# A change to a kernel

A Trainium2 kernel in raw Bass. Each change is traced through the code before it is run; then its result is given, and at the end why.

## The inputs

From the reference program:

~~~python
D_MODEL = 1024
BATCH = 1
SEQ = 512
DEPTH = 1
HEAD_DIM = 64
DIFF_HEADS = 4
DIFF_VDIM = 2 * HEAD_DIM
DIFF_WIDTH = DIFF_HEADS * DIFF_VDIM
DIL_HEADS = 4
DIL_WIDTH = DIL_HEADS * HEAD_DIM
DIL_WINDOWS = (128, 512, 2048)
DIL_DILATIONS = (1, 4, 16)
DIL_NKEYS = DIL_WINDOWS[0] // DIL_DILATIONS[0] + 1
MEM_HEADS = 4
MEM_WIDTH = MEM_HEADS * HEAD_DIM
N_MEM = 256
D_MIX = DIFF_WIDTH + DIL_WIDTH + MEM_WIDTH
C_DIFF_Q = 0
C_DIFF_K = C_DIFF_Q + DIFF_WIDTH
C_DIFF_V = C_DIFF_K + DIFF_WIDTH
C_DIL_Q = C_DIFF_V + DIFF_WIDTH
C_DIL_K = C_DIL_Q + DIL_WIDTH
C_DIL_V = C_DIL_K + DIL_WIDTH
C_MEM_Q = C_DIL_V + DIL_WIDTH
D_IN = C_MEM_Q + MEM_WIDTH
Q_BLOCK = 128
DIL_Q_BLOCK = 64
N_EXPERTS = 32
TOP_K = 4
D_FF = D_MODEL
SWIGLU_ALPHA = 1.702
SWIGLU_LIMIT = 7.0
MOE_BLOCK = 256
NORM_EPS = 1e-5
kernel_name = "hymba_diff_dilated_mem_moe_block"
_drawn_inputs = setup_inputs
def setup_inputs(seed: int = 0) -> dict:
    key = jax.random.key(seed)
    ks = jax.random.split(key, 18)
    f32 = jnp.float32
    def nrm(k, shape, scale):
        return jax.random.normal(k, shape, f32) * scale
    return {
        "x": nrm(ks[0], (BATCH, SEQ, D_MODEL), 1.0),
        "mem": nrm(ks[1], (BATCH, N_MEM, D_MODEL), 1.0),
        "attn_norm_g": 1.0 + nrm(ks[2], (DEPTH, D_MODEL), 0.02),
        "mem_norm_g": 1.0 + nrm(ks[3], (DEPTH, D_MODEL), 0.02),
        "w_in": nrm(ks[4], (DEPTH, D_MODEL, D_IN), D_MODEL ** -0.5),
        "diff_lambda_qk": nrm(ks[5], (DEPTH, 4, HEAD_DIM), 0.1),
        "diff_subln_g": 1.0 + nrm(ks[6], (DEPTH, DIFF_VDIM), 0.02),
        "w_mem_kv": nrm(ks[7], (DEPTH, D_MODEL, 2 * MEM_WIDTH), D_MODEL ** -0.5),
        "w_out": nrm(ks[8], (DEPTH, D_MIX, D_MODEL), D_MIX ** -0.5),
        "ffn_norm_g": 1.0 + nrm(ks[9], (DEPTH, D_MODEL), 0.02),
        "w_router": nrm(ks[10], (DEPTH, D_MODEL, N_EXPERTS), D_MODEL ** -0.5),
        "b_router": nrm(ks[11], (DEPTH, N_EXPERTS), 0.01),
        "w_gate_up": nrm(ks[12], (DEPTH, N_EXPERTS, D_MODEL, 2 * D_FF), D_MODEL ** -0.5),
        "b_gate_up": nrm(ks[13], (DEPTH, N_EXPERTS, 2 * D_FF), 0.01),
        "w_down": nrm(ks[14], (DEPTH, N_EXPERTS, D_FF, D_MODEL), D_FF ** -0.5),
        "b_down": nrm(ks[15], (DEPTH, N_EXPERTS, D_MODEL), 0.01),
        "final_norm_g": 1.0 + nrm(ks[16], (D_MODEL,), 0.02),
    }
def setup_inputs(seed=0):
    import zlib
    import numpy as np
    out = dict(_drawn_inputs(seed))
    spreads = {}
    factors = {'mem_norm_g': 6.366,
     'b_gate_up': 23.871,
     'b_down': 27.567,
     'final_norm_g': 8.171,
     'diff_lambda_qk': 3.029,
     'diff_subln_g': 6.07,
     'ffn_norm_g': 3.053,
     'b_router': 4.22}
    for name, (base, spread) in spreads.items():
        noise = np.random.default_rng([zlib.crc32(name.encode()), seed]).standard_normal(out[name].shape)
        drawn = base * np.exp(spread * noise) if base else spread * noise
        out[name] = __import__('jax').numpy.asarray(drawn.astype(out[name].dtype))
    for name, factor in factors.items():
        out[name] = (out[name] * factor).astype(out[name].dtype)
    return out
~~~

## The kernel

This version passes the check below. Parts that the changes do not touch are left out, as marked.

~~~python
import math
from contextlib import ExitStack
import numpy as np
import concourse.bass as bass
from concourse import mybir
F32 = mybir.dt.float32
F32R = mybir.dt.float32r
I32 = mybir.dt.int32
U32 = mybir.dt.uint32
ALU = mybir.AluOpType
ACT = mybir.ActivationFunctionType
AX_X = mybir.AxisListType.X
P = 128
D = 1024
KT = D // P
# ... lines 16 to 18 left out
DH = 64
HEADS = 4
DIL = ((128, 1), (512, 4), (2048, 16))
E = 32
TOPK = 4
# ... lines 24 to 29 stand in the diff
NEG = -1e30
UC = 512
HALF = KT // 2 * UC
PHASE_A_UNITS = 8
MAX_BLOCKS = 48
MAX_LOOPS = 46
# ... lines 36 to 75 left out
def hymba_layer(nc, x, mem, attn_norm_g, mem_norm_g, w_in, diff_lambda_qk, diff_subln_g, w_mem_kv,
# ... lines 77 to 87 left out
    gu_dram = w_gate_up[0].rearrange("e (k p) n -> e p k n", p=P)
    dn_dram = w_down[0].rearrange("e (k p) n -> e p k n", p=P)
    with ExitStack() as ctx:
        def sb(name, shape, dt):
            return ctx.enter_context(nc.sbuf_tensor(name, shape, dt))
        def sem(name):
            return ctx.enter_context(nc.semaphore(name))
        raw = sb("raw", [P, 6, HALF], F32)
        w_hi = sb("w_hi", [P, 4, HALF], F32R)
        w_lo = sb("w_lo", [P, 4, HALF], F32R)
        R = sb("turned", [P, 2 * KT * S], F32R)
        F = sb("arena", [P, 15360], F32)
        cst = sb("cst", [P, N_CONST], F32)
        gains = sb("gains", [P, 3 * KT + 1], F32)
# ... lines 102 to 108 stand in the diff
        iota = cst[:, C_IOTA:C_IOTA + P]
        g_attn, g_mem, g_ffn = (gains[:, i * KT:(i + 1) * KT] for i in range(3))
# ... lines 111 to 113 left out
        xr = F[:, 0:4096].rearrange("p (t d) -> p t d", t=NT)
# ... lines 115 to 121 left out
        mem_k = F[:, 8704:9216].rearrange("p (t n) -> p t n", t=2)
        pos = F[:, 9216:13312].rearrange("p (h u) -> p h u", h=8)
        probs = F[:, 13312:15360].rearrange("p (i j s) -> p i j s", i=2, j=2)
        diff_v = raw[:, 4, :].rearrange("p (t n) -> p t n", t=NT)
        pt = raw[:, 5, 0:1024].rearrange("p (i s) -> p i s", i=2)
# ... lines 127 to 132 stand in the diff
            at[0] += n
            assert at[0] <= 12288
            return F[:, at[0] - n:at[0]]
# ... lines 136 to 163 left out
        exp_i = tabs[:, 6, :].bitcast(I32)
        loops_i = tabs[:, 7, 0:1].bitcast(I32)
        idx_gather = F[:, 15000:15001].bitcast(I32)
        idx_scatter = F[:, 15001:15002].bitcast(I32)
        bias_in = F[0:2 * E, 0:3 * FF]
# ... lines 169 to 176 stand in the diff
        bias = R[:, 4 * D:7 * D]
        pick = R[:, 7 * D:7 * D + P]
        pick_y = R[:, 7 * D + P:7 * D + 2 * P]
        gains_turned, gains_ready = sem("gains_turned"), sem("gains_ready")
        const_in, gains_in, mem_in, x_in, pos_in, lam_in_s = (
            sem(n) for n in ("const_in", "gains_in", "mem_in", "x_in", "pos_in", "lam_in_s"))
        raw_in = [sem(f"raw_in{i}") for i in range(6)]
        hi_ready, lo_ready, half_used = sem("hi_ready"), sem("lo_ready"), sem("half_used")
        dve_seq = sem("dve_seq")
        squares = sem("squares")
        normed = sem("normed")
        turn_in, turn_hi, turn_lo = sem("turn_in"), sem("turn_hi"), sem("turn_lo")
        proj_in, proj_out = sem("proj_in"), sem("proj_out")
        lam_dots, lam_exp, lam_ready = sem("lam_dots"), sem("lam_exp"), sem("lam_ready")
        sc_ready, max_done, exp_done, prob_ready = (
            sem(n) for n in ("sc_ready", "max_done", "exp_done", "prob_ready"))
        pt_in, pt_out, mix_lo, pv_done, out_done = (
# ... lines 194 to 200 stand in the diff
        chosen_ready, rank_in, hot_ready, tab_in, tab_ready = (
            sem(n) for n in ("chosen_ready", "rank_in", "hot_ready", "tab_in", "tab_ready"))
        bias_in_s, bias_ready = sem("bias_in_s"), sem("bias_ready")
        idx_ready, h_in, y_sent, x1_sent = (sem(n) for n in ("idx_ready", "h_in", "y_sent", "x1_sent"))
# ... lines 205 to 212 stand in the diff
        tasks = attention_tasks()
        real = {t: i for i, t in enumerate(t for t in tasks if t and t[0] != "mix")}
# ... lines 215 to 229 left out
        TILES = [(0, MEM, True, 0, 0), (0, MEM, True, P, 0), (0, MEM, False, MEM, 0), (0, MEM, False, MEM, P)]
# ... lines 231 to 236 left out
        TILES = [t + (all(other[0] != t[0] for other in TILES[n + 1:]),) for n, t in enumerate(TILES)]
# ... lines 238 to 249 left out
        def wait_tile(eng, n):
            if TILES[n][5]:
# ... lines 252 to 261 stand in the diff
            sp.dma_start(mr, mem_rows).then_inc(mem_in, 16)
            sp.dma_start(cst[:, :], const).then_inc(const_in, 16)
            for i, g in enumerate((attn_norm_g, mem_norm_g, ffn_norm_g)):
                sp.dma_start(gain_rows[i * KT:(i + 1) * KT, :], g.rearrange("o (k p) -> (o k) p", p=P)).then_inc(gains_in, 16)
            sp.dma_start(gain_rows[3 * KT:, :], diff_subln_g).then_inc(gains_in, 16)
            def first_phase(half):
                u, k0 = half // 2, half % 2 * (KT // 2)
                sp.dma_start(raw[:, half % 4, :].rearrange("p (k n) -> p k n", k=KT // 2),
                             phase_a[u][:, k0:k0 + KT // 2, :]).then_inc(raw_in[half % 4], 16)
            first_phase(0)
            first_phase(1)
            sp.dma_start(xr, x_rows).then_inc(x_in, 16)
            for half in range(2, 2 * PHASE_A_UNITS):
                if half >= 4:
                    sp.wait_ge(lo_ready, half - 3)
                first_phase(half)
                if half == 3:
# ... lines 279 to 332 stand in the diff
            for t in range(NT):
                sp.wait_ge(fin_out, t + 1)
                sp.dma_start(out_rows[:, t, :], xr[:, t, :]).then_inc(out_sent, 16)
            sp.wait_ge(rows_out, 16 * NT)
            sp.wait_ge(out_sent, 16 * NT)
        @block.gpsimd
        def _(pool):
            pool.dma_start(lam_in, diff_lambda_qk.to_broadcast([P, 4, DH])).then_inc(lam_in_s, 16)
# ... lines 341 to 346 stand in the diff
            for i in range(2):
                pool.dma_start(F[i * E:(i + 1) * E, 0:2 * FF], b_gate_up[0]).then_inc(bias_in_s, 16)
                pool.dma_start(F[i * E:(i + 1) * E, 2 * FF:3 * FF], b_down[0]).then_inc(bias_in_s, 16)
            pool.wait_ge(tab_ready, 1)
            pool.wait_ge(rows_out, 16 * NT)
            pool.dma_start(g_final, final_norm_g.unsqueeze(0).to_broadcast([P, D])).then_inc(gf_in, 16)
            loops = pool.value_load(loops_i[0:1, :], min_val=E - 1, max_val=MAX_LOOPS)
            def gather(column, n):
                n = n if isinstance(n, int) else pool.snap(n)
                pool.tensor_copy(idx_gather, tok_i[:, column]).then_inc(idx_ready, 1)
                pool.wait_ge(idx_ready, n)
                pool.sem_inc(gather_go, 1)
# ... lines 359 to 367 stand in the diff
                pool.tensor_copy(idx_scatter, sum_row_i[:, bass.ds(b, 1)]).then_inc(idx_ready, 1)
                pool.wait_ge(idx_ready, copied)
                pool.wait_ge(y_free, rows)
# ... lines 371 to 381 stand in the diff
        @block.scalar
        def _(a):
            def hi(half, slot, raw_ap, raw_sem, value):
                a.wait_ge(raw_sem, value)
                if not isinstance(half, int) or half >= 4:
                    a.wait_ge(half_used, half - 3)
# ... lines 388 to 398 stand in the diff
            a.wait_ge(mem_in, 16)
            for t in range(2):
# ... lines 401 to 406 left out
            for k in range(KT):
                a.wait_ge(turn_in, k + 1)
                a.activation(act_hi[:, k, 0:MEM], psum[k][:, 0:MEM], ACT.Copy,
                             scale=g_mem[:, k:k + 1]).then_inc(turn_hi, 1)
# ... lines 411 to 439 left out
            for i in range(STEPS):
# ... lines 441 to 460 left out
                if is_real(t):
# ... lines 462 to 465 left out
                    if t[0] == "mem":
                        if r >= 2:
                            a.wait_ge(pt_in, turned_index(r - 2) + 1)
                        a.activation(probs[:, r % 2, 0, 0:n], psum[2 * (r % 2)][:, 0:n], ACT.Exp,
                                     bias=st[:, 2:3], scale=SCALE, accum_out=st[:, 4:5]).then_inc(exp_done, 1)
                    else:
                        branches = 2 if t[0] == "diff" else 1
                        for j in range(branches):
                            ins = a.activation(probs[:, r % 2, j, 0:n], probs[:, r % 2, j, 0:n], ACT.Exp,
                                               bias=st[:, 2 + j:3 + j], accum_out=st[:, 4 + j:5 + j])
# ... lines 476 to 480 left out
            for t in range(NT):
                for q in range(2):
                    i = 2 * t + q
                    a.wait_ge(ht_in, i + 1)
                    if t >= 2:
# ... lines 486 to 510 stand in the diff
                a.wait_ge(y_sent, sent)
                for c in range(2):
                    ins = a.activation(y_row[:, c * 512:(c + 1) * 512], psum[4 + c][:, :], ACT.Copy,
                                       scale=gate_t[:, column])
                ins.then_inc(y_free, 1)
            a.wait_ge(tab_ready, 1)
            a.sem_inc(y_free, 1)
# ... lines 518 to 586 stand in the diff
                mean_square(xr[:, t, :], t)
        @block.vector
        def _(v):
            seq = [0]
            def link(ins):
                seq[0] += 1
                ins.then_inc(dve_seq, 1)
                v.wait_ge(dve_seq, seq[0])
            def rsqrt(n):
# ... lines 596 to 599 left out
                for _ in range(3):
                    link(v.scalar_tensor_tensor(out=t1, in0=y, scalar=-0.5, in1=y, op0=ALU.mult, op1=ALU.mult))
                    link(v.tensor_tensor(t2, t1, ms, ALU.mult))
                    link(v.scalar_tensor_tensor(out=y, in0=t2, scalar=1.5, in1=y, op0=ALU.add, op1=ALU.mult))
            def lo(half, slot, raw_ap):
                v.wait_ge(hi_ready, half + 1)
                v.tensor_tensor(w_lo[:, slot, :], raw_ap, w_hi[:, slot, :].bitcast(F32),
# ... lines 607 to 615 stand in the diff
            v.wait_ge(gains_ready, 1)
            v.wait_ge(squares, 2)
            rsqrt(2)
            for t in range(2):
                v.tensor_scalar(mr[:, t, :], mr[:, t, :], nrm[:, 1, t:t + 1], None, ALU.mult).then_inc(normed, 1)
# ... lines 621 to 724 left out
            for i in range(ALL_STEPS):
# ... lines 726 to 731 left out
                if task(i - LAG_V) is not None:
                    finish(task(i - LAG_V))
# ... lines 734 to 751 stand in the diff
                                 top_f[:, :, 0:TOPK].unsqueeze(3).to_broadcast([P, NT, TOPK, E]), ALU.is_equal))
            link(v.tensor_tensor(chosen, picked[:, :, 0, :], picked[:, :, 1, :], ALU.add))
# ... lines 754 to 760 stand in the diff
            for j in (2, 3):
                link(v.scalar_tensor_tensor(out=n_blk, in0=count, scalar=float(P * j), in1=n_blk,
                                            op0=ALU.is_gt, op1=ALU.add))
# ... lines 764 to 795 left out
            pairs = NT * TOPK
# ... lines 797 to 805 left out
            for i in range(4):
                v.tensor_tensor(lane_hot[:, 4 * i:4 * i + 4, :], iota.unsqueeze(1).to_broadcast([P, 4, P]),
                                loc_f[:, 4 * i:4 * i + 4].unsqueeze(2).to_broadcast([P, 4, P]),
                                ALU.is_equal).then_inc(hot_ready, 1)
# ... lines 810 to 815 stand in the diff
            v.wait_ge(tab_in, 1)
            link(v.tensor_copy(tok_f, psum[1][:, 0:MAX_BLOCKS]))
            link(v.tensor_copy(gate_t, psum[1][:, MAX_BLOCKS:2 * MAX_BLOCKS]))
            link(v.tensor_scalar(idle_f, tok_f, 0.0, cst[:, C_IDLE:C_IDLE + 1], ALU.is_equal, ALU.mult))
            link(v.scalar_tensor_tensor(out=tok_f, in0=tok_f, scalar=-1.0, in1=idle_f, op0=ALU.add, op1=ALU.add))
            link(v.tensor_copy(sum_row_i, tok_f))
            link(v.tensor_scalar(tok_f, tok_f, float(S - 1), None, ALU.min))
            v.tensor_copy(tok_i, tok_f).then_inc(tab_ready, 1)
# ... lines 824 to 835 stand in the diff
                                ha[:, 4 * q:4 * q + 4, :].bitcast(F32), ALU.subtract).then_inc(alo_ready, 1)
# ... lines 837 to 938 stand in the diff
            for t in range(NT):
                v.scalar_tensor_tensor(out=xr[:, t, :], in0=xr[:, t, :], scalar=nrm[:, 1, t:t + 1], in1=g_final,
                                       op0=ALU.mult, op1=ALU.mult).then_inc(fin_out, 1)
        @block.tensor
        def _(pe):
            def three(bank, a, b, first=False, last=False):
                pe.matmul(bank, a[0], b[0], start=first, stop=False)
                pe.matmul(bank, a[0], b[1], start=False, stop=False)
                return pe.matmul(bank, a[1], b[0], start=False, stop=last)
            def w_part(slot, c0, c1):
                return w_hi[:, slot, c0:c1], w_lo[:, slot, c0:c1]
            def project(n, part=None):
                u, width, turned_out, c0, s0, is_last = TILES[n]
                bank = psum[proj_bank(n)][:, 0:width]
                for k in range(KT) if part is None else range(part * (KT // 2), (part + 1) * (KT // 2)):
                    half = 2 * u + k // 4
                    at0 = k % 4 * UC + c0
# ... lines 956 to 1065 left out
                                        start=kb == 0, stop=kb == nb - 1)
                    ins.then_inc(pv_done, 1)
# ... lines 1068 to 1074 stand in the diff
                    i = 2 * t + q
                    if i >= 4:
# ... lines 1077 to 1086 left out
            for t in range(NT):
                bank = psum[0][:, t * E:(t + 1) * E]
# ... lines 1089 to 1094 left out
            for i in range(NT * TOPK):
                if i % 4 == 0:
                    pe.wait_ge(hot_ready, i // 4 + 1)
                ins = pe.matmul(psum[1][:, 0:2 * MAX_BLOCKS], lane_hot[:, i, :],
# ... lines 1099 to 1136 stand in the diff
                pe.wait_ge(pick_y_ready, b + 1)
                for c in range(2):
# ... lines 1139 to 1188 stand in the diff
    import concourse.bacc as bacc
    from concourse.bass_utils import run_bass_kernel_spmd
# ... lines 1191 to 1202 left out
~~~

## The check

Each version is built for the chip and then run in the instruction-level simulator with its race detector on. The run must end, and the outputs must be finite and agree with the reference within bounds. A version can fail by a data race, a semaphore race, a deadlock, NaN or inf, wrong values, a read of memory that it has not written, or a refusal by the build. The simulator fills memory that was never written with NaN and refuses most reads of bytes that still belong to an earlier tile.

## Change 1, to the kernel above

~~~diff
--- before.py
+++ after.py
@@ -24,6 +24,7 @@
 FF = 1024
 LIMIT = 7.0
 ALPHA = 1.702
+SIG_LIMIT = 1.0 / (1.0 + math.exp(-ALPHA * LIMIT))
 EPS = 1e-5
 LAM_INIT = 0.8 - 0.6 * math.exp(-0.3 * 0)
 SCALE = DH ** -0.5
@@ -102,7 +103,9 @@
         stat = sb("stat", [P, 8, 8], F32)
         nrm = sb("nrm", [P, 4, 16], F32)
         lamw = sb("lamw", [P, 8], F32)
-        psum = [ctx.enter_context(nc.psum_tensor(f"bank{i}", [P, 512], F32)) for i in range(8)]
+        gu_psum = ctx.enter_context(nc.psum_tensor("gu_bank", [P, 4 * 512], F32))
+        psum = [gu_psum[:, i * 512:(i + 1) * 512] for i in range(4)]
+        psum += [ctx.enter_context(nc.psum_tensor(f"bank{i}", [P, 512], F32))[:, :] for i in range(4, 8)]
         ident = cst[:, C_IDENT:C_IDENT + P]
         tri = cst[:, C_TRI:C_TRI + P]
         ones = cst[:, C_ONES:C_ONES + P]
@@ -127,6 +130,7 @@
         mix = raw[:, 5, 1024:2048].rearrange("p (i n) -> p i n", i=2)
         xn = F[:, 4096:8192].rearrange("p (t d) -> p t d", t=NT)
         hT = F[:, 8192:10240].rearrange("p (i k s) -> p i k s", i=2, k=KT)
+        g_row = F[:, 12288:13312]
         w_rt = F[:, 10240:10496].rearrange("p (k e) -> p k e", k=KT)
         at = [10496]
         def small(n):
@@ -169,8 +173,7 @@
         h_row = F[:, 4096:5120]
         act = F[:, 5120:6144]
         y_row = F[:, 6144:7168]
-        gate_c, up_c, prod_c, sig_c = (F[:, 7168 + 512 * i:7680 + 512 * i].rearrange("p (i n) -> p i n", i=2)
-                                       for i in range(4))
+        up_t, sig_t = F[:, 7168:8192], F[:, 8192:9216]
         g_final = F[:, 9728:10752]
         hx, lx = (R[:, i * D:(i + 1) * D].rearrange("p (k s) -> p k s", k=KT) for i in (0, 1))
         ha, la = (R[:, i * D:(i + 1) * D].rearrange("p (k s) -> p k s", k=KT) for i in (2, 3))
@@ -194,7 +197,7 @@
             sem(n) for n in ("pt_in", "pt_out", "mix_lo", "pv_done", "out_done"))
         x_again, wo_done, x1_ready = sem("x_again"), sem("wo_done"), sem("x1_ready")
         rows_out = sem("rows_out")
-        router_in, router_g = sem("router_in"), sem("router_g")
+        router_in, g_row_in = sem("router_in"), sem("g_row_in")
         ht_in, ht_out, lg_in, lg_out = sem("ht_in"), sem("ht_out"), sem("lg_in"), sem("lg_out")
         top_ready, gates_e = sem("top_ready"), sem("gates_e")
         gather_go, scatter_go = sem("gather_go"), sem("scatter_go")
@@ -205,8 +208,8 @@
         xtp_done, xhi_ready, xlo_ready = sem("xtp_done"), sem("xhi_ready"), sem("xlo_ready")
         atp_done, ahi_ready, alo_ready = sem("atp_done"), sem("ahi_ready"), sem("alo_ready")
         pick_ready, pick_y_ready, ybias_done = sem("pick_ready"), sem("pick_y_ready"), sem("ybias_done")
-        gu_done, gu_free, gate_ready, sig_ready, prod_ready, act_ready = (
-            sem(n) for n in ("gu_done", "gu_free", "gate_ready", "sig_ready", "prod_ready", "act_ready"))
+        gu_done, up_ready, prod_ready, sig_ready, act_ready = (
+            sem(n) for n in ("gu_done", "up_ready", "prod_ready", "sig_ready", "act_ready"))
         y_free = sem("y_free")
         gf_in, fin_in, fin_out = sem("gf_in"), [sem(f"fin_in{t}") for t in range(NT)], sem("fin_out")
         out_sent = sem("out_sent")
@@ -252,10 +255,9 @@
                 eng.wait_ge(half_used, 2 * TILES[n][0] + 2)
             else:
                 eng.wait_ge(proj_in, sum(not t[5] for t in TILES[:n + 1]))
-        def raw_slot(m, h):
-            return (2 * m + h) % 6
-        def raw_value(m, h):
-            return 16 * ((4 if raw_slot(m, h) < 4 else 0) + (2 * m + h) // 6 + 1)
+        GU, DN = KT, KT // 2
+        def raw_value(i):
+            return 16 * ((4 if i % 6 < 4 else 0) + i // 6 + 1)
         block = ctx.enter_context(nc.Block())
         @block.sync
         def _(sp):
@@ -279,54 +281,42 @@
                     sp.dma_start(pos, postab.rearrange("h p u -> p h u")).then_inc(pos_in, 16)
             sp.wait_ge(pt_in, turned[("mix", 0, NT - 1)] + 1)
             sp.dma_start(xr, x_rows).then_inc(x_again, 16)
-            def gate_up(e, c, m, b=None):
-                for h in range(2):
-                    if b is not None or 2 * m + h >= 6:
-                        sp.wait_ge(lo_ready, 11 + 2 * m + h if b is None else b * 12 + (11 + 2 * m + h))
-                    sp.dma_start(raw[:, raw_slot(m, h), :].rearrange("p (k n) -> p k n", k=KT // 2),
-                                 gu_dram[bass.ds(e, 1), :, h * (KT // 2):(h + 1) * (KT // 2), c * UC:(c + 1) * UC]
-                                 .rearrange("e p k n -> p (e k) n")).then_inc(raw_in[raw_slot(m, h)], 16)
-            def down(e, c, m, b=None):
-                for h in range(2):
-                    sp.wait_ge(lo_ready, 11 + 2 * m + h if b is None else b * 12 + (11 + 2 * m + h))
-                    k0 = c * (KT // 2) + h * (KT // 4)
-                    sp.dma_start(raw[:, raw_slot(m, h), :].rearrange("p (k n) -> p k n", k=KT // 4),
-                                 dn_dram[bass.ds(e, 1), :, k0:k0 + KT // 4, :]
-                                 .rearrange("e p k n -> p (e k) n")).then_inc(raw_in[raw_slot(m, h)], 16)
-            sp.wait_ge(lo_ready, 14)
-            gate_up(0, 0, 0)
-            sp.wait_ge(lo_ready, 16)
-            gate_up(0, 1, 1)
+            def gate_up(e, k, i, free=None):
+                if free is not None:
+                    sp.wait_ge(lo_ready, free)
+                sp.dma_start(raw[:, i % 6, :].rearrange("p (e n) -> p e n", e=1),
+                             gu_dram[bass.ds(e, 1), :, k, :]
+                             .rearrange("e p n -> p e n")).then_inc(raw_in[i % 6], 16)
+            def down(e, j, i, free):
+                sp.wait_ge(lo_ready, free)
+                sp.dma_start(raw[:, i % 6, :].rearrange("p (k n) -> p k n", k=2),
+                             dn_dram[bass.ds(e, 1), :, 2 * j:2 * j + 2, :]
+                             .rearrange("e p k n -> p (e k) n")).then_inc(raw_in[i % 6], 16)
+            for k in range(4):
+                gate_up(0, k, k, 13 + k)
             sp.wait_ge(mix_lo, 2 * NT)
             sp.wait_ge(pv_done, NR)
-            gate_up(0, 2, 2)
+            gate_up(0, 4, 4)
+            gate_up(0, 5, 5)
             sp.wait_ge(wo_done, 2 * NT)
             sp.dma_start(sum_dram[0:S, :].rearrange("(t p) d -> p t d", p=P), xr).then_inc(x1_sent, 16)
             for t in range(NT):
                 sp.wait_ge(normed, 6 + t + 1)
                 sp.dma_start(h_dram[t * P:(t + 1) * P, :], xn[:, t, :]).then_inc(rows_out, 16)
-            gate_up(0, 3, 3)
+            gate_up(0, 6, 6, 17)
+            gate_up(0, 7, 7, 18)
             sp.wait_ge(tab_ready, 1)
             loops = sp.value_load(loops_i[0:1, :], min_val=E - 1, max_val=MAX_LOOPS)
-            gate_up(sp.value_load(exp_i[0:1, 1:2], min_val=0, max_val=E - 1), 0, 4)
-            down(0, 0, 5)
-            with sp.Fori(1, loops) as b:
-                before, e, after = (sp.value_load(exp_i[0:1, bass.ds(b + i, 1)], min_val=0, max_val=E - 1)
-                                    for i in (-1, 0, 1))
-                gate_up(e, 1, 0, b)
-                gate_up(e, 2, 1, b)
-                gate_up(e, 3, 2, b)
-                down(before, 1, 3, b)
-                gate_up(after, 0, 4, b)
-                down(e, 0, 5, b)
-            before = sp.value_load(exp_i[0:1, bass.ds(loops - 1, 1)], min_val=0, max_val=E - 1)
+            with sp.Fori(1, loops + 1) as b:
+                before, e = (sp.value_load(exp_i[0:1, bass.ds(b + i, 1)], min_val=0, max_val=E - 1)
+                             for i in (-1, 0))
+                for k in range(GU):
+                    gate_up(e, k, GU + k, b * 12 + (7 + k))
+                for j in range(DN):
+                    down(before, j, 2 * GU + j, b * 12 + (7 + GU + j))
             e = sp.value_load(exp_i[0:1, bass.ds(loops, 1)], min_val=0, max_val=E - 1)
-            gate_up(e, 1, 0, loops)
-            gate_up(e, 2, 1, loops)
-            gate_up(e, 3, 2, loops)
-            down(before, 1, 3, loops)
-            down(e, 0, 4, loops)
-            down(e, 1, 5, loops)
+            for j in range(DN):
+                down(e, j, GU + j, loops * 12 + (19 + j))
             sp.wait_ge(y_sent, loops * 16 + 32)
             for t in range(NT):
                 sp.dma_start(xr[:, t, :], sum_dram[t * P:(t + 1) * P, :]).then_inc(fin_in[t], 16)
@@ -341,6 +331,7 @@
             pool.wait_ge(exp_done, NR)
             pool.dma_start(w_rt, w_router[0].rearrange("(k p) e -> p k e", p=P)).then_inc(router_in, 16)
             pool.dma_start(br_row, b_router).then_inc(router_in, 16)
+            pool.dma_start(g_row, ffn_norm_g.to_broadcast([P, D])).then_inc(g_row_in, 16)
             pool.wait_ge(normed, 6 + NT)
             pool.wait_ge(x1_sent, 16)
             pool.dma_start(sum_dram[S:ROWS, :], xn[:, 0, :]).then_inc(y_sent, 16)
@@ -359,9 +350,8 @@
                 pool.indirect_dma_start(h_row, None, h_dram,
                                         bass.IndirectOffsetOnAxis(idx_gather, 0)).then_inc(h_in, 16)
             gather(slice(0, 1), 1)
-            for b in (0, 1):
-                pool.wait_ge(xtp_done, b + 1)
-                gather(slice(b + 1, b + 2), b + 2)
+            pool.wait_ge(xtp_done, 1)
+            gather(slice(1, 2), 2)
             def scatter(b, n_idx):
                 copied, rows, sent = pool.snap(n_idx), pool.snap(b + 2), pool.snap(b * 16 + 16)
                 pool.wait_ge(y_sent, sent)
@@ -371,11 +361,10 @@
                 pool.sem_inc(scatter_go, 1)
                 pool.indirect_dma_start(sum_dram, bass.IndirectOffsetOnAxis(idx_scatter, 0),
                                         y_row, None, compute_op=ALU.add).then_inc(y_sent, 16)
-            with pool.Fori(1, loops) as b:
-                pool.wait_ge(xtp_done, b + 2)
-                gather(bass.ds(b + 2, 1), b * 2 + 2)
-                scatter(b - 1, b * 2 + 3)
-            scatter(loops - 1, loops * 2 + 2)
+            with pool.Fori(1, loops + 1) as b:
+                pool.wait_ge(xtp_done, b + 1)
+                gather(bass.ds(b + 1, 1), b * 2 + 1)
+                scatter(b - 1, b * 2 + 2)
             scatter(loops, loops * 2 + 3)
             pool.wait_ge(y_sent, loops * 16 + 32)
             pool.wait_ge(h_in, loops * 16 + 32)
@@ -388,11 +377,10 @@
                 a.activation(w_hi[:, slot, :], raw_ap, ACT.Copy).then_inc(hi_ready, 1)
             def hi_a(half):
                 hi(half, half % 4, raw[:, half % 4, :], raw_in[half % 4], 16 * (half // 4 + 1))
-            def hi_m(m, h, b=None):
-                half = 16 + 2 * m + h
-                value = raw_value(m, h)
-                hi(half if b is None else b * 12 + half, half % 4, raw[:, raw_slot(m, h), :],
-                   raw_in[raw_slot(m, h)], value if b is None else b * 32 + value)
+            def hi_m(i, b=None):
+                half, value = 16 + i, raw_value(i)
+                hi(half if b is None else (b - 1) * 12 + half, half % 4, raw[:, i % 6, :],
+                   raw_in[i % 6], value if b is None else (b - 1) * 32 + value)
             def mean_square(src, col):
                 a.activation(junk, src, ACT.Square, scale=1.0 / math.sqrt(D),
                              accum_out=nrm[:, 0, col:col + 1]).then_inc(squares, 1)
@@ -486,25 +474,22 @@
                         a.wait_ge(lg_in, t - 1)
                     a.activation(hT[:, t % 2, 4 * q:4 * q + 4, :],
                                  psum[i % 4][:, :].rearrange("p (k s) -> p k s", k=4), ACT.Copy).then_inc(ht_out, 1)
-                hi_m(t // 2, t % 2)
+                hi_m(t)
             a.wait_ge(top_ready, 1)
             for t in range(NT):
                 a.activation(gate_e[:, t, :], top[:, t, 0:TOPK], ACT.Exp, bias=ntop[:, t:t + 1],
                              accum_out=gate_s[:, t:t + 1]).then_inc(gates_e, 1)
             def turn_x(q, n):
                 a.wait_ge(xtp_done, n)
-                bank = psum[6 + q][:, :].rearrange("p (k s) -> p k s", k=4)
-                for k in range(4):
-                    ins = a.activation(hx[:, 4 * q + k, :], bank[:, k, :], ACT.Copy,
-                                       scale=g_ffn[:, 4 * q + k:4 * q + k + 1])
-                ins.then_inc(xhi_ready, 1)
+                a.activation(hx[:, 4 * q:4 * q + 4, :],
+                             psum[6 + q][:, :].rearrange("p (k s) -> p k s", k=4), ACT.Copy).then_inc(xhi_ready, 1)
             def turn_act(q, n):
                 a.wait_ge(atp_done, n)
                 a.activation(ha[:, 4 * q:4 * q + 4, :],
                              psum[6 + q][:, :].rearrange("p (k s) -> p k s", k=4), ACT.Copy).then_inc(ahi_ready, 1)
-            def sigmoid(c, n):
-                a.wait_ge(gate_ready, n)
-                a.activation(sig_c[:, c % 2, :], gate_c[:, c % 2, :], ACT.Sigmoid,
+            def sigmoid(n):
+                a.wait_ge(prod_ready, n)
+                a.activation(sig_t, gu_psum[:, :].rearrange("p (i two) -> p two i", two=2)[:, 0, :], ACT.Sigmoid,
                              scale=ALPHA).then_inc(sig_ready, 1)
             def y_out(used, column, sent):
                 a.wait_ge(half_used, used)
@@ -518,69 +503,31 @@
             loops = a.value_load(loops_i[0:1, :], min_val=E - 1, max_val=MAX_LOOPS)
             turn_x(0, 1)
             turn_x(1, 1)
-            hi_m(2, 0)
-            hi_m(2, 1)
-            hi_m(3, 0)
-            sigmoid(0, 1)
-            hi_m(3, 1)
-            hi_m(4, 0)
-            sigmoid(1, 2)
-            hi_m(4, 1)
-            sigmoid(2, 3)
-            a.wait_ge(half_used, 16 + 2 * 3 + 1)
+            for i in range(4, GU):
+                hi_m(i)
+            for i in range(GU, GU + 3):
+                hi_m(i)
+            sigmoid(1)
             turn_x(0, 2)
-            a.wait_ge(half_used, 16 + 2 * 3 + 2)
             turn_x(1, 2)
-            sigmoid(3, 4)
-            hi_m(5, 0)
-            turn_act(0, 1)
-            hi_m(5, 1)
-            with a.Fori(1, loops) as b:
-                hi_m(0, 0, b)
-                turn_act(1, b * 2)
-                sigmoid(0, b * 4 + 1)
-                hi_m(0, 1, b)
-                hi_m(1, 0, b)
-                hi_m(1, 1, b)
-                hi_m(2, 0, b)
-                sigmoid(1, b * 4 + 2)
-                hi_m(2, 1, b)
-                hi_m(3, 0, b)
-                sigmoid(2, b * 4 + 3)
-                a.wait_ge(half_used, b * 12 + (16 + 2 * 2 + 1))
+            hi_m(GU + 3)
+            with a.Fori(1, loops + 1) as b:
+                for i in range(4, 7):
+                    hi_m(GU + i, b)
+                turn_act(0, b)
+                turn_act(1, b)
+                for i in range(7, 12):
+                    hi_m(GU + i, b)
+                sigmoid(b + 1)
                 turn_x(0, b + 2)
-                hi_m(3, 1, b)
-                a.wait_ge(half_used, b * 12 + (16 + 2 * 2 + 2))
                 turn_x(1, b + 2)
-                hi_m(4, 0, b)
-                hi_m(4, 1, b)
-                sigmoid(3, b * 4 + 4)
-                y_out(b * 12 + (16 + 2 * 3 + 2), bass.ds(b - 1, 1), b * 16)
-                hi_m(5, 0, b)
-                turn_act(0, b * 2 + 1)
-                hi_m(5, 1, b)
+                for i in range(12, 16):
+                    hi_m(GU + i, b)
+                y_out(b * 12 + (16 + GU), bass.ds(b - 1, 1), b * 16)
             b = loops
-            hi_m(0, 0, b)
-            turn_act(1, b * 2)
-            sigmoid(0, b * 4 + 1)
-            hi_m(0, 1, b)
-            hi_m(1, 0, b)
-            hi_m(1, 1, b)
-            hi_m(2, 0, b)
-            sigmoid(1, b * 4 + 2)
-            hi_m(2, 1, b)
-            hi_m(3, 0, b)
-            sigmoid(2, b * 4 + 3)
-            hi_m(3, 1, b)
-            hi_m(4, 0, b)
-            sigmoid(3, b * 4 + 4)
-            y_out(b * 12 + (16 + 2 * 3 + 2), bass.ds(b - 1, 1), b * 16)
-            turn_act(0, b * 2 + 1)
-            hi_m(4, 1, b)
-            hi_m(5, 0, b)
-            turn_act(1, b * 2 + 2)
-            hi_m(5, 1, b)
-            y_out(b * 12 + (16 + 2 * 5 + 2), bass.ds(b, 1), b * 16 + 16)
+            turn_act(0, b + 1)
+            turn_act(1, b + 1)
+            y_out(b * 12 + (16 + GU + DN), bass.ds(b, 1), b * 16 + 16)
             for t in range(NT):
                 a.wait_ge(fin_in[t], 16)
                 a.wait_ge(squares, 10 + t)
@@ -607,9 +554,9 @@
                                 ALU.subtract).then_inc(lo_ready, 1)
             def lo_a(half):
                 lo(half, half % 4, raw[:, half % 4, :])
-            def lo_m(m, h, b=None):
-                half = 16 + 2 * m + h
-                lo(half if b is None else b * 12 + half, half % 4, raw[:, raw_slot(m, h), :])
+            def lo_m(i, b=None):
+                half = 16 + i
+                lo(half if b is None else (b - 1) * 12 + half, half % 4, raw[:, i % 6, :])
             v.wait_ge(gains_turned, 1)
             link(v.tensor_copy(gains[:, :], psum[0][:, 0:3 * KT + 1]))
             v.tensor_scalar(g_mix, g_mix, 1.0 - LAM_INIT, None, ALU.mult).then_inc(gains_ready, 1)
@@ -734,18 +681,19 @@
                 if i in SPLIT:
                     lo_a(SPLIT[i])
             v.wait_ge(router_in, 32)
-            v.tensor_tensor(w_rt, w_rt, g_ffn.unsqueeze(2).to_broadcast([P, KT, E]), ALU.mult).then_inc(router_g, 1)
+            v.wait_ge(g_row_in, 16)
             v.wait_ge(squares, 6 + NT)
             rsqrt(NT)
             for t in range(NT):
-                v.tensor_scalar(xn[:, t, :], xr[:, t, :], nrm[:, 1, t:t + 1], None, ALU.mult).then_inc(normed, 1)
+                v.scalar_tensor_tensor(out=xn[:, t, :], in0=xr[:, t, :], scalar=nrm[:, 1, t:t + 1], in1=g_row,
+                                       op0=ALU.mult, op1=ALU.mult).then_inc(normed, 1)
             for t in range(NT):
                 v.wait_ge(lg_in, t + 1)
                 link(v.tensor_copy(lg[:, t, :], psum[4 + t][:, 0:E]))
                 link(v.max(top[:, t, :], lg[:, t, :]))
                 link(v.max_index(top_i[:, t, :], top[:, t, :], lg[:, t, :]))
                 if t < NT - 1:
-                    lo_m(t // 2, t % 2)
+                    lo_m(t)
             v.tensor_scalar(ntop, top[:, :, 0], -1.0, None, ALU.mult).then_inc(top_ready, 1)
             link(v.tensor_copy(top_f, top_i))
             link(v.tensor_tensor(picked, iota[:, 0:E].unsqueeze(1).unsqueeze(1).to_broadcast([P, NT, TOPK, E]),
@@ -754,7 +702,7 @@
             link(v.tensor_tensor(chosen, chosen, picked[:, :, 2, :], ALU.add))
             v.tensor_tensor(chosen, chosen, picked[:, :, 3, :], ALU.add).then_inc(chosen_ready, 1)
             link(v.memset(cum, 0.0))
-            lo_m(1, 1)
+            lo_m(3)
             v.wait_ge(rank_in, 1)
             count = psum[0][:, NT * E:(NT + 1) * E]
             link(v.tensor_scalar(n_blk, count, float(P), 1.0, ALU.is_gt, ALU.add))
@@ -810,6 +758,8 @@
             v.wait_ge(bias_in_s, 64)
             v.wait_ge(half_used, 16)
             v.memset(R[2 * E:P, 4 * D:7 * D].bitcast(F32), 0.0)
+            up_bias = bias_in[:, 0:2 * FF].rearrange("p (i two) -> p two i", two=2)[:, 1, :]
+            link(v.tensor_scalar(up_bias, up_bias, 1.0, None, ALU.add))
             link(v.tensor_copy(bias[0:2 * E, :], bias_in))
             v.tensor_tensor(bias[E:2 * E, :], bias_in[E:2 * E, :], bias[E:2 * E, :].bitcast(F32),
                             ALU.subtract).then_inc(bias_ready, 1)
@@ -824,12 +774,8 @@
             v.wait_ge(tab_ready, 1)
             def turn_x(q, n):
                 v.wait_ge(xhi_ready, n)
-                bank = psum[6 + q][:, :].rearrange("p (k s) -> p k s", k=4)
-                for k in range(4):
-                    kk = 4 * q + k
-                    ins = v.scalar_tensor_tensor(out=lx[:, kk, :], in0=bank[:, k, :], scalar=g_ffn[:, kk:kk + 1],
-                                                 in1=hx[:, kk, :].bitcast(F32), op0=ALU.mult, op1=ALU.subtract)
-                ins.then_inc(xlo_ready, 1)
+                v.tensor_tensor(lx[:, 4 * q:4 * q + 4, :], psum[6 + q][:, :].rearrange("p (k s) -> p k s", k=4),
+                                hx[:, 4 * q:4 * q + 4, :].bitcast(F32), ALU.subtract).then_inc(xlo_ready, 1)
             def turn_act(q, n):
                 v.wait_ge(ahi_ready, n)
                 v.tensor_tensor(la[:, 4 * q:4 * q + 4, :], psum[6 + q][:, :].rearrange("p (k s) -> p k s", k=4),
@@ -837,102 +783,55 @@
             def choose(into, ready, column):
                 v.tensor_scalar(into, cst[:, C_ROWMOD:C_ROWMOD + 1].to_broadcast([P, P]), exp_f[:, column], None,
                                 ALU.is_equal).then_inc(ready, 1)
-            def clamp(c, n):
+            def clamp(n):
                 v.wait_ge(gu_done, n)
-                pairs = psum[c][:, :].rearrange("p (i two) -> p two i", two=2)
-                v.tensor_scalar(gate_c[:, c % 2, :], pairs[:, 0, :], LIMIT, None, ALU.min).then_inc(gate_ready, 1)
-                v.tensor_scalar(up_c[:, c % 2, :], pairs[:, 1, :], LIMIT, -LIMIT, ALU.min,
-                                ALU.max).then_inc(gu_free, 1)
-                v.wait_ge(gu_free, n + 4)
-                v.scalar_tensor_tensor(out=prod_c[:, c % 2, :], in0=up_c[:, c % 2, :], scalar=1.0,
-                                       in1=gate_c[:, c % 2, :], op0=ALU.add, op1=ALU.mult).then_inc(prod_ready, 1)
-            def activate(c, n):
+                pairs = gu_psum[:, :].rearrange("p (i two) -> p two i", two=2)
+                v.tensor_scalar(up_t, pairs[:, 1, :], 1.0 + LIMIT, 1.0 - LIMIT, ALU.min, ALU.max).then_inc(up_ready, 1)
+                v.wait_ge(up_ready, n)
+                v.scalar_tensor_tensor(out=up_t, in0=pairs[:, 0, :], scalar=LIMIT, in1=up_t, op0=ALU.min,
+                                       op1=ALU.mult).then_inc(prod_ready, 1)
+            def activate(n, turns):
                 v.wait_ge(sig_ready, n)
-                v.wait_ge(prod_ready, n)
-                v.tensor_tensor(act[:, c * 256:(c + 1) * 256], prod_c[:, c % 2, :], sig_c[:, c % 2, :],
-                                ALU.mult).then_inc(act_ready, 1)
-            v.sem_inc(gu_free, 4)
+                if turns is not None:
+                    v.wait_ge(atp_done, turns)
+                v.scalar_tensor_tensor(out=act, in0=sig_t, scalar=SIG_LIMIT, in1=up_t, op0=ALU.min,
+                                       op1=ALU.mult).then_inc(act_ready, 1)
             loops = v.value_load(loops_i[0:1, :], min_val=E - 1, max_val=MAX_LOOPS)
             choose(pick, pick_ready, slice(0, 1))
             turn_x(0, 1)
             turn_x(1, 2)
-            lo_m(2, 0)
-            lo_m(2, 1)
-            clamp(0, 1)
-            lo_m(3, 0)
-            activate(0, 1)
-            lo_m(3, 1)
-            clamp(1, 2)
-            lo_m(4, 0)
-            activate(1, 2)
-            lo_m(4, 1)
-            clamp(2, 3)
-            activate(2, 3)
+            for i in range(4, GU):
+                lo_m(i)
+            for i in range(GU, GU + 2):
+                lo_m(i)
+            clamp(1)
+            choose(pick, pick_ready, slice(1, 2))
+            choose(pick_y, pick_y_ready, slice(0, 1))
+            lo_m(GU + 2)
             turn_x(0, 3)
             turn_x(1, 4)
-            v.wait_ge(gu_done, 4)
-            choose(pick, pick_ready, slice(1, 2))
-            clamp(3, 4)
-            activate(3, 4)
-            choose(pick_y, pick_y_ready, slice(0, 1))
-            lo_m(5, 0)
-            turn_act(0, 1)
-            lo_m(5, 1)
-            clamp(0, 5)
-            with v.Fori(1, loops) as b:
-                lo_m(0, 0, b)
+            activate(1, None)
+            lo_m(GU + 3)
+            with v.Fori(1, loops + 1) as b:
+                for i in range(4, 7):
+                    lo_m(GU + i, b)
+                turn_act(0, b * 2 - 1)
                 turn_act(1, b * 2)
-                lo_m(0, 1, b)
-                lo_m(1, 0, b)
-                activate(0, b * 4 + 1)
-                lo_m(1, 1, b)
-                clamp(1, b * 4 + 2)
-                lo_m(2, 0, b)
-                activate(1, b * 4 + 2)
-                lo_m(2, 1, b)
-                clamp(2, b * 4 + 3)
-                lo_m(3, 0, b)
-                activate(2, b * 4 + 3)
+                for i in range(7, 11):
+                    lo_m(GU + i, b)
+                clamp(b + 1)
+                choose(pick, pick_ready, bass.ds(b + 1, 1))
+                lo_m(GU + 11, b)
                 turn_x(0, b * 2 + 3)
-                lo_m(3, 1, b)
                 turn_x(1, b * 2 + 4)
-                v.wait_ge(gu_done, b * 4 + 4)
-                choose(pick, pick_ready, bass.ds(b + 1, 1))
-                lo_m(4, 0, b)
-                clamp(3, b * 4 + 4)
-                lo_m(4, 1, b)
-                activate(3, b * 4 + 4)
+                activate(b + 1, b)
                 v.wait_ge(ybias_done, b)
                 choose(pick_y, pick_y_ready, bass.ds(b, 1))
-                lo_m(5, 0, b)
-                turn_act(0, b * 2 + 1)
-                lo_m(5, 1, b)
-                clamp(0, b * 4 + 5)
+                for i in range(12, 16):
+                    lo_m(GU + i, b)
             b = loops
-            lo_m(0, 0, b)
-            turn_act(1, b * 2)
-            lo_m(0, 1, b)
-            lo_m(1, 0, b)
-            activate(0, b * 4 + 1)
-            lo_m(1, 1, b)
-            clamp(1, b * 4 + 2)
-            lo_m(2, 0, b)
-            activate(1, b * 4 + 2)
-            lo_m(2, 1, b)
-            clamp(2, b * 4 + 3)
-            lo_m(3, 0, b)
-            activate(2, b * 4 + 3)
-            lo_m(3, 1, b)
-            clamp(3, b * 4 + 4)
-            v.wait_ge(ybias_done, b)
-            choose(pick_y, pick_y_ready, bass.ds(b, 1))
-            lo_m(4, 0, b)
-            activate(3, b * 4 + 4)
             turn_act(0, b * 2 + 1)
-            lo_m(4, 1, b)
-            lo_m(5, 0, b)
             turn_act(1, b * 2 + 2)
-            lo_m(5, 1, b)
             v.wait_ge(gf_in, 16)
             v.wait_ge(squares, 10 + NT)
             rsqrt(NT)
@@ -1068,7 +967,6 @@
             pe.wait_ge(exp_done, NR)
             pe.wait_ge(out_done, NR)
             pe.wait_ge(router_in, 32)
-            pe.wait_ge(router_g, 1)
             for t in range(NT):
                 pe.wait_ge(normed, 6 + t + 1)
                 for q in range(2):
@@ -1099,38 +997,32 @@
                                 blk_hot[:, i, 0:2, :].rearrange("p j b -> p (j b)"),
                                 start=i == 0, stop=i == NT * TOPK - 1)
             ins.then_inc(tab_in, 1)
-            def half_in(m, h, b):
-                half = 16 + 2 * m + h
-                pe.wait_ge(lo_ready, half + 1 if b is None else b * 12 + (half + 1))
+            def half_in(i, b):
+                half = 16 + i
+                pe.wait_ge(lo_ready, half + 1 if b is None else (b - 1) * 12 + (half + 1))
                 return half % 4
-            def gate_up(m, c, b, n_free, rows=None, n_pick=None, turns=None):
-                pe.wait_ge(gu_free, n_free)
-                for h in range(2):
-                    slot = half_in(m, h, b)
-                    if rows is not None:
-                        pe.wait_ge(xlo_ready, rows[h])
-                    for kk in range(4):
-                        k = 4 * h + kk
-                        ins = three(psum[c][:, :], (hx[:, k, :], lx[:, k, :]), w_part(slot, kk * UC, (kk + 1) * UC),
-                                    first=k == 0)
-                    ins.then_inc(half_used, 1)
-                    if turns is not None:
-                        turn_acts(h, turns[h])
-                if n_pick is not None:
-                    pe.wait_ge(pick_ready, n_pick)
-                pe.matmul(psum[c][:, :], pick, bias[:, c * 512:(c + 1) * 512], start=False,
-                          stop=True).then_inc(gu_done, 1)
+            def gate_up(k, i, b):
+                slot = half_in(i, b)
+                for c in range(4):
+                    ins = three(psum[c], (hx[:, k, :], lx[:, k, :]), w_part(slot, c * 512, (c + 1) * 512),
+                                first=k == 0)
+                ins.then_inc(half_used, 1)
+            def gu_bias(n_pick):
+                pe.wait_ge(pick_ready, n_pick)
+                for c in range(4):
+                    ins = pe.matmul(psum[c], pick, bias[:, c * 512:(c + 1) * 512], start=False, stop=True)
+                ins.then_inc(gu_done, 1)
             def turn_rows(n_h):
                 pe.wait_ge(h_in, n_h)
                 for k in range(KT):
                     ins = pe.transpose(psum[6 + k // 4][:, k % 4 * P:(k % 4 + 1) * P],
                                        h_row[:, k * P:(k + 1) * P], ident)
                 ins.then_inc(xtp_done, 1)
-            def turn_acts(q, n):
+            def turn_acts(n):
                 pe.wait_ge(act_ready, n)
-                for k in range(4):
-                    c0 = (4 * q + k) * P
-                    ins = pe.transpose(psum[6 + q][:, k * P:(k + 1) * P], act[:, c0:c0 + P], ident)
+                for k in range(KT):
+                    ins = pe.transpose(psum[6 + k // 4][:, k % 4 * P:(k % 4 + 1) * P],
+                                       act[:, k * P:(k + 1) * P], ident)
                 ins.then_inc(atp_done, 1)
             def y_bias(b):
                 pe.wait_ge(y_free, b + 1)
@@ -1139,50 +1031,46 @@
                     ins = pe.matmul(psum[4 + c][:, :], pick_y, bias[:, 2 * FF + c * 512:2 * FF + (c + 1) * 512],
                                     start=True, stop=False)
                 ins.then_inc(ybias_done, 1)
-            def down(m, u, b, n_act, turn=None):
-                pe.wait_ge(alo_ready, n_act)
-                for h in range(2):
-                    slot = half_in(m, h, b)
-                    for kk in range(2):
-                        k = 4 * u + 2 * h + kk
-                        for c in range(2):
-                            at0 = kk * D + c * 512
-                            ins = three(psum[4 + c][:, :], (ha[:, k, :], la[:, k, :]),
-                                        w_part(slot, at0, at0 + 512), last=k == KT - 1)
-                    ins.then_inc(half_used, 1)
-                    if turn is not None and h == 0:
-                        turn_acts(1, turn)
+            def down(j, i, b):
+                slot = half_in(i, b)
+                for kk in range(2):
+                    k = 2 * j + kk
+                    for c in range(2):
+                        at0 = kk * D + c * 512
+                        ins = three(psum[4 + c], (ha[:, k, :], la[:, k, :]),
+                                    w_part(slot, at0, at0 + 512), last=k == KT - 1)
+                ins.then_inc(half_used, 1)
             turn_rows(16)
+            pe.wait_ge(xlo_ready, 1)
+            for k in range(GU):
+                if k == 4:
+                    pe.wait_ge(xlo_ready, 2)
+                gate_up(k, k, None)
             pe.wait_ge(bias_ready, 1)
-            gate_up(0, 0, None, 1, rows=(1, 2), n_pick=1)
-            gate_up(1, 1, None, 2)
+            gu_bias(1)
             turn_rows(32)
-            gate_up(2, 2, None, 3)
-            gate_up(3, 3, None, 4)
-            gate_up(4, 0, None, 5, rows=(3, 4), n_pick=2, turns=(2, 4))
-            y_bias(0)
-            down(5, 0, None, 1)
             pe.wait_ge(tab_ready, 1)
             loops = pe.value_load(loops_i[0:1, :], min_val=E - 1, max_val=MAX_LOOPS)
-            with pe.Fori(1, loops) as b:
-                gate_up(0, 1, b, b * 4 + 2)
+            with pe.Fori(1, loops + 1) as b:
+                pe.wait_ge(sig_ready, b)
+                pe.wait_ge(xlo_ready, b * 2 + 2)
+                for k in range(GU):
+                    gate_up(k, GU + k, b)
+                    if k == 2:
+                        turn_acts(b)
+                gu_bias(b + 1)
                 pe.wait_ge(alo_ready, b * 2)
                 turn_rows(b * 16 + 32)
-                gate_up(1, 2, b, b * 4 + 3)
-                gate_up(2, 3, b, b * 4 + 4)
-                down(3, 1, b, b * 2)
-                gate_up(4, 0, b, b * 4 + 5, rows=(b * 2 + 3, b * 2 + 4), n_pick=b + 2, turns=(b * 4 + 2, b * 4 + 4))
-                y_bias(b)
-                down(5, 0, b, b * 2 + 1)
+                y_bias(b - 1)
+                for j in range(DN):
+                    down(j, 2 * GU + j, b)
             b = loops
-            gate_up(0, 1, b, b * 4 + 2)
-            gate_up(1, 2, b, b * 4 + 3)
-            gate_up(2, 3, b, b * 4 + 4)
-            down(3, 1, b, b * 2)
-            turn_acts(0, b * 4 + 2)
+            pe.wait_ge(xlo_ready, b * 2 + 4)
+            turn_acts(b + 1)
             y_bias(b)
-            down(4, 0, b, b * 2 + 1, turn=b * 4 + 4)
-            down(5, 1, b, b * 2 + 2)
+            pe.wait_ge(alo_ready, b * 2 + 2)
+            for j in range(DN):
+                down(j, GU + j, b + 1)
 _INS = ["x", "mem", "attn_norm_g", "mem_norm_g", "w_in", "diff_lambda_qk", "diff_subln_g", "w_mem_kv", "w_out",
         "ffn_norm_g", "w_router", "b_router", "w_gate_up", "b_gate_up", "w_down", "b_down", "final_norm_g"]
 def kernel(**inputs):
~~~

### Trace

1. The diff, in order.
 - New constant `SIG_LIMIT`.
 - PSUM banks 0-3 become one tensor `gu_psum`; `psum` becomes a list of APs.
 - `g_row = F[:, 12288:13312]`; the gate/up/prod/sig chunks become `up_t` F[7168:8192] and `sig_t` F[8192:9216].
 - Semaphores: `router_g` becomes `g_row_in`; `gu_free` and `gate_ready` go, `up_ready` comes.
 - SP: the weight stream is numbered i, raw slot i%6, 8 gate/up halves plus 4 down halves per trip, `Fori(1, loops + 1)`.
 - Pool: `g_row` load; gather one block ahead.
 - ACT: `hi_m(i)`, unscaled `turn_x`, one `sigmoid` over 1024 values.
 - DVE: gain folded into `xn`, +1 folded into the up bias, whole-block `clamp` and `activate`.
 - PE: k outer over four banks, whole `turn_acts`, and down of block b-1 inside trip b.

2. Does `g_row` overwrite live data? It covers the tail of `pos` (9216:13312), and `probs` starts at 13312. The load is issued after `pool.wait_ge(exp_done, NR)`, when the position terms have been used. `small` stops at 12288, so none of its tiles meet it. `junk` is defined in lines left out. The SP loads `pos` at half 3 with no wait on `squares`, while early `mean_square` calls write `junk`, so `junk` inside `pos` would already conflict there. The reader waits `g_row_in` 16.

3. Is the router still right? `w_rt` no longer receives the gain; `xn` does, so the dot product is equal. PE waits `router_in` 32, which covers the DMA, now the only printed writer of `w_rt`. Gathered rows carry the gain too, so unscaled `turn_x` is consistent. The spare rows of `sum_dram` are filled with other but finite numbers.

4. Is the algebra kept? Old: (clip(up,-7,7)+1)·min(g,7)·sigmoid(α·min(g,7)). New: the bias gives up+1, clipped to [-6, 8], which equals clip(up)+1. Sigmoid is monotone, so `min(sig, SIG_LIMIT)` equals the sigmoid of the clamped gate. The bias gets its +1 on all 64 rows before the hi copy, behind a `link`; rows 32-63 then become the remainder. hi+lo sums to b+1 once.

5. Raw slots. Phase A puts four DMAs on each of slots 0-3. i=0: `raw_value` = 80, the fifth DMA. i=4: 16, the first. i=8: slot 2, 96, the sixth (4 + i=2 + i=8). i=20: 128, the eighth. Each trip adds 12 indices, so two DMAs per slot, matching `(b - 1) * 32`.
 Freeing: i=k waits 13+k, the lo of half 12+k. i=6,7 wait 17,18. At b=1, i=8 waits 19, the lo of half 18 (i=2); i=16 waits 27, the lo of half 26 (i=10). Tail i=8+j waits `loops * 12 + (19 + j)`, again six back. All agree.

6. First block. ACT `hi_m(4)` is half 20 and needs `half_used` 17, given by PE at k=0. `hi_m(10)` is half 26 and needs 23, given at k=6. DVE does lo 4 to 9, then `clamp(1)`. PE needs only lo 24 for k=7, so `gu_done` reaches 1 with nothing blocked. ACT's `sigmoid(1)` follows `hi_m(10)`, and DVE's `lo_m(10)` follows `clamp`. `turn_rows(32)` needs the second gather, which needs only `xtp_done` 1. `turn_x` then reaches `xlo_ready` 4, and `activate(1, None)` and half 27 follow.
 The first writes of `act` and `up_t` fall on old `xn`; PE reached `gu_done` through a gather issued after the Pool waited `rows_out`, so those stores have landed.

7. Trip b=1. PE waits `sig_ready` 1 and `xlo_ready` 4, then k=0..2 use halves 24-26. ACT `hi_m(14)`, half 30, needs `half_used` 27, met before `turn_acts(1)`. `act_ready` 1 came before the trip. Half 27 has its lo (28) from before the trip, so k=3 runs. ACT then does halves 31-35; the last needs 32, met by k=7. DVE stops after half 34 at `clamp(2)`; PE needs only `lo_ready` 32 and `pick_ready` 2 for `gu_bias`, so the clamp is reached.
 After `gu_bias`, PE waits `alo_ready` 2 and `h_in` 48; the Pool's third gather needs `xtp_done` 2. `y_bias(0)` needs `y_free` 1, and down uses halves 32-35. DVE supplies half 35 right after the clamp. ACT half 39 needs 36, met by the last down, and `y_out(36)` follows. Is there a cycle through `ybias_done`? DVE waits it after `activate(2, 1)`, while PE's `y_bias` needs only the earlier `pick_y`. None.

8. Middle and last trips. Entering b=2 the stream has lo to half 39, `sig_ready` 2, `xlo_ready` 6, `y_free` 2, the same relative state as b=1. At b=loops the Pool gathers column loops+1 ≤ 47 of 48. Totals: gathers loops+2, matching `h_in` `loops * 16 + 32`; `idx_ready` 2b+1 then 2b+2, tail 2·loops+3. The tail needs `atp_done` loops+1, `alo_ready` 2·loops+2, and `half_used` 16+GU+DN+12·loops = 28+12·loops. One fill plus loops+1 scatters give `y_sent` `loops * 16 + 32`. ACT's and DVE's last four halves in trip `loops` are the tail's down halves. Counts close.

9. PSUM and shared buffers. Can engines meet in banks 0-3? DVE reads twice, ACT reads after `prod_ready`, PE writes after `sig_ready`: a chain. The Trainium skill's PSUM page makes any two engines in one bank and quadrant an error, so banks 6 and 7 need the same care: `turn_acts` follows `xlo_ready` 2b+2 and `turn_rows` follows `alo_ready` 2b; DVE reads each bank after ACT's increment. Banks 4 and 5 go through `half_used` and `y_free`.
 `count` in bank 0 and the table in bank 1 are read before `tab_ready`, which the first gather follows.

10. Same-engine and cross-engine reuse. `up_t` is read back only after `v.wait_ge(up_ready, n)`, the wait that the skill's VectorE page requires for a DVE read after write. `act` is rewritten only after `atp_done` b. `sigmoid(n+1)` waits `prod_ready` n+1, produced after `activate(n)` in DVE's FIFO. `hx` and `lx` are rewritten only after the `turn_rows` that follows PE's last use; `pick` after `gu_done`, `pick_y` after `ybias_done`.

11. Operand legality. Each matmul targets one 512-column bank. DVE and ACT read all four banks with step 2; the Trainium skill (advanced details) allows one instruction to read several banks. Each DVE instruction has at most one PSUM tensor input. The gate/up DMA maps [1,128,2048] onto [128,1,2048]. PSUM totals 4+4 banks.

12. The riskiest access is PE's rewrite of the single-buffered banks 0-3 while DVE and ACT still use them; `pe.wait_ge(sig_ready, b)` closes it, since the sigmoid itself waits on `prod_ready`. What remains is hidden layout around `g_row` and builder details. No fault was found, so the forecast is a pass.

Verdict before the run: it passes the check (chance of passing: 87 in 100).

### Result

The version passed the check. It also gave the right result on a Trainium2 chip.

## Why change 1 passed

A near version deadlocked:

~~~text
DeadlockException: Deadlock detected!
simulate(): machine quiescent with 6 timeline(s) still parked — deadlock:
  Core 0: ACT waits for SP, SP waits for DVE, DVE waits for ACT.
  The program has branches, so an instruction said to be still to come may never run.
  Core 0: ACT is stuck at I-1044 (RegisterAlu, just before kernel.py:377): raw_in2 (Sem110) is 1072 and must be >= 1088. SP I-285 (DMACopy, kernel.py:292) would add 16, but comes 1 instruction after I-4412, where SP is stuck.
[cut]
~~~

From that version to this one:

~~~diff
--- before.py
+++ after.py
@@ -308,5 +308,5 @@
             sp.wait_ge(tab_ready, 1)
             loops = sp.value_load(loops_i[0:1, :], min_val=E - 1, max_val=MAX_LOOPS)
-            with sp.Fori(1, loops) as b:
+            with sp.Fori(1, loops + 1) as b:
                 before, e = (sp.value_load(exp_i[0:1, bass.ds(b + i, 1)], min_val=0, max_val=E - 1)
                              for i in (-1, 0))
@@ -362,5 +362,5 @@
                 pool.indirect_dma_start(sum_dram, bass.IndirectOffsetOnAxis(idx_scatter, 0),
                                         y_row, None, compute_op=ALU.add).then_inc(y_sent, 16)
-            with pool.Fori(1, loops) as b:
+            with pool.Fori(1, loops + 1) as b:
                 pool.wait_ge(xtp_done, b + 1)
                 gather(bass.ds(b + 1, 1), b * 2 + 1)
@@ -512,5 +512,5 @@
             turn_x(1, 2)
             hi_m(GU + 3)
-            with a.Fori(1, loops) as b:
+            with a.Fori(1, loops + 1) as b:
                 for i in range(4, 7):
                     hi_m(GU + i, b)
@@ -813,5 +813,5 @@
             activate(1, None)
             lo_m(GU + 3)
-            with v.Fori(1, loops) as b:
+            with v.Fori(1, loops + 1) as b:
                 for i in range(4, 7):
                     lo_m(GU + i, b)
@@ -1052,5 +1052,5 @@
             pe.wait_ge(tab_ready, 1)
             loops = pe.value_load(loops_i[0:1, :], min_val=E - 1, max_val=MAX_LOOPS)
-            with pe.Fori(1, loops) as b:
+            with pe.Fori(1, loops + 1) as b:
                 pe.wait_ge(sig_ready, b)
                 pe.wait_ge(xlo_ready, b * 2 + 2)
~~~

The easiest place to break is the join between the rolled loop and its tail. Block `loops` is finished with counts such as `loops * 12 + (19 + j)`, which assume `loops` trips. `sp.Fori(1, loops + 1)`, and its twins on the other four engines, supply them.

The near version stops at `Fori(1, loops)`, one trip short. Its message shows ACT wanting `raw_in2` 1088. From `raw_value`, index 20 gives 128 + 32·(b - 1), so b = 31. ACT is at `hi_m(GU + 12, 31)`, index 380, half 396. That half is the first tail down: GU + 12·31 = 380. The missing load is at line 292, the DMA in `down`, which uses raw slot 2 only in the tail. The last trip there is `loops - 1`, so `loops` was 32.

SP then waits for `lo_ready` 32·12 + 19 = 403. DVE has finished half 395, so `lo_ready` is 396, and it waits for ACT's half 396. ACT waits for SP's load, one instruction past SP's wait. That is the cycle reported. With `loops` trips the same tail needs an `lo_ready` that is 12·loops + 19, while DVE reaches 12·loops + 24 before needing it.

The rule is from the code: trip count and tail thresholds must agree. The message names the engines.

The trace in hindsight. Step 8 decided it: it recounts the tail for b = loops and finds that gathers, `idx_ready`, `half_used` and `y_sent` close; step 5 closes the tail's `lo_ready` waits. Step 8 used the loop end silently, without saying that one trip fewer would leave SP short by 7 (403 against 396).

Step 2 rested on left-out lines for `junk` and for the last use of `pos`; the run settles that `g_row` there raises no fault in the simulator, and the chip gave the right result. The doubts in step 12 about layout and builder details are settled likewise.

To carry over. When a software-pipelined loop is rerolled and its tail uses `b = loops`, compare the number of trips run with the number the tail's semaphore thresholds assume, on every engine.
